# A change to a kernel

A Trainium2 kernel in raw Bass for eight cores. Each change is traced through the code before it is run; then its result is given, and at the end why.

## The inputs

From the reference program:

~~~python
D_MODEL = 2048
BATCH = 1
SEQ = 256
DEPTH = 1
DEC_BATCH = 8
DEC_SEQ = 4
PAST_LEN = 2048
PAGE_SIZE = 128
HEAD_DIM = 128
MLSTM_HEADS = 8
GDN_HEADS = 8
MLSTM_WIDTH = MLSTM_HEADS * HEAD_DIM
GDN_WIDTH = GDN_HEADS * HEAD_DIM
MIX_WIDTH = MLSTM_WIDTH + GDN_WIDTH
CONV_W = 4
N_META = 16
CHUNK = 64
D_FF = -(-8 * D_MODEL // (3 * 256)) * 256
EPS = 1e-6
IN_SIZES = (MLSTM_WIDTH,) * 4 + (MLSTM_HEADS,) * 2 + (GDN_WIDTH,) * 4 + (GDN_HEADS,) * 2
IN_COLS = sum(IN_SIZES)
kernel_name = "hymba_mlstm_gdn_decode_step"
_drawn_inputs = setup_inputs
def setup_inputs(seed: int = 0) -> dict:
    key = jax.random.key(seed)
    ks = jax.random.split(key, 32)
    f32 = jnp.float32
    nrm = lambda k, shape, s: jax.random.normal(k, shape, f32) * s
    gain = lambda k, shape: 1.0 + 0.05 * jax.random.normal(k, shape, f32)
    dt = jnp.exp(jax.random.uniform(ks[20], (DEPTH, GDN_HEADS), f32, np.log(1e-3), np.log(1e-1)))
    return {
        "x_prompt": nrm(ks[0], (BATCH, SEQ, D_MODEL), 1.0),
        "x_sample": nrm(ks[1], (DEC_BATCH, DEC_SEQ, D_MODEL), 1.0),
        "state_mlstm_C": nrm(ks[2], (DEPTH, DEC_BATCH, MLSTM_HEADS, HEAD_DIM, HEAD_DIM), 0.1),
        "state_mlstm_n": nrm(ks[3], (DEPTH, DEC_BATCH, MLSTM_HEADS, HEAD_DIM), 0.5),
        "state_mlstm_m": 2.0 + nrm(ks[4], (DEPTH, DEC_BATCH, MLSTM_HEADS), 1.0),
        "state_gdn_S": nrm(ks[5], (DEPTH, DEC_BATCH, GDN_HEADS, HEAD_DIM, HEAD_DIM), 0.05),
        "state_gdn_conv": nrm(ks[6], (DEPTH, DEC_BATCH, CONV_W - 1, 3 * GDN_WIDTH), 0.5),
        "meta_tokens": nrm(ks[7], (N_META, D_MODEL), 1.0),
        "norm_pre_mix": gain(ks[8], (DEPTH, D_MODEL)),
        "norm_post_mix": gain(ks[9], (DEPTH, D_MODEL)),
        "norm_pre_ffn": gain(ks[10], (DEPTH, D_MODEL)),
        "norm_post_ffn": gain(ks[11], (DEPTH, D_MODEL)),
        "w_in": nrm(ks[12], (DEPTH, D_MODEL, IN_COLS), D_MODEL ** -0.5),
        "mlstm_b_i": nrm(ks[13], (DEPTH, MLSTM_HEADS), 0.1),
        "mlstm_b_f": 3.0 + nrm(ks[14], (DEPTH, MLSTM_HEADS), 0.5),
        "mlstm_norm": gain(ks[15], (DEPTH, MLSTM_HEADS, HEAD_DIM)),
        "gdn_conv_w": nrm(ks[16], (DEPTH, CONV_W, 3 * GDN_WIDTH), CONV_W ** -0.5),
        "gdn_A_log": jnp.log(jax.random.uniform(ks[17], (DEPTH, GDN_HEADS), f32, 1.0, 16.0)),
        "gdn_dt_bias": jnp.log(jnp.expm1(dt)),
        "gdn_norm": gain(ks[18], (DEPTH, GDN_HEADS, HEAD_DIM)),
        "w_out": nrm(ks[19], (DEPTH, MIX_WIDTH, D_MODEL), MIX_WIDTH ** -0.5),
        "w_gate_up": nrm(ks[21], (DEPTH, D_MODEL, 2 * D_FF), D_MODEL ** -0.5),
        "w_down": nrm(ks[22], (DEPTH, D_FF, D_MODEL), D_FF ** -0.5),
    }
def setup_inputs(seed=0):
    import zlib
    import numpy as np
    out = dict(_drawn_inputs(seed))
    spreads = {}
    factors = {}
    for name, (base, spread) in spreads.items():
        noise = np.random.default_rng([zlib.crc32(name.encode()), seed]).standard_normal(out[name].shape)
        drawn = base * np.exp(spread * noise) if base else spread * noise
        out[name] = __import__('jax').numpy.asarray(drawn.astype(out[name].dtype))
    for name, factor in factors.items():
        out[name] = (out[name] * factor).astype(out[name].dtype)
    return out
~~~

## The kernel

This version passes the check below. Parts that the changes do not touch are left out, as marked.

~~~python
from contextlib import ExitStack
import numpy as np
import concourse.bass as bass
from concourse import mybir
F32 = mybir.dt.float32
F32R = mybir.dt.float32r
U8 = mybir.dt.uint8
ALU = mybir.AluOpType
ACT = mybir.ActivationFunctionType
CORES = 8
P = 128
D = 2048
KT = D // P
H = 8
DEC = 4
META, SEQ = 16, 256
NP = META + SEQ
OWN_P = SEQ // CORES
OWN = OWN_P + DEC
TAPS = 4
HALO = TAPS - 1
# ... lines 22 to 24 left out
TP = 3 * P
OWN0 = T - OWN
HQ = HALO + OWN
LO = 64
# ... lines 29 to 36 left out
DVE_LEVELS = 5
SQUARES = -(-T // 32) * 32
LEVELS = 7
# ... lines 40 to 45 stand in the diff
Y_SAMPLE = NP + HALO
B_GB, B_G, B_EG, B_E, B_R, B_IN = 0, T, T + OWN, T + 2 * OWN, T + 2 * OWN + 1, T + 3 * OWN + 1
B_W = B_IN + DEC
K_G, K_EG, K_E, K_R, K_IN = (x - B_G for x in (B_G, B_EG, B_E, B_R, B_IN))
GATE_COLS = 7
# ... lines 51 to 55 left out
def constant_tables():
# ... lines 57 to 59 left out
    cols = {"ident": np.eye(P), "ones": np.ones((P, P)), "mean": np.full((P, P), 1.0 / P)}
# ... lines 61 to 69 left out
    group = np.where(j < OWN_P, 0, np.where(j < OWN, 1, 2))
# ... lines 71 to 100 left out
_, CONST_AT, _, _, _ = constant_tables()
CONST_W = max(b for _, b in CONST_AT.values())
class Steps:
    def __init__(self, sem, names):
        self.sem, self.names, self.done = sem, names.split(), 0
    def at(self, it, name):
        return it * len(self.names) + self.names.index(name) + 1
    def step(self, name):
        assert self.names[self.done % len(self.names)] == name, (name, self.names[self.done % len(self.names)])
        self.done += 1
        return self.sem, 1
def need(eng, *steps):
    for c, it, name in steps:
        if it >= 0:
            eng.wait_ge(c.sem, c.at(it, name))
U_OUT = 8 * H
U_FF = U_OUT + KT
FF_ORDER = [("gu", 0, i) for i in range(8)]
# ... lines 119 to 126 left out
LAST_W = 2048 // LAST_PARTS
UNITS = U_FF + len(FF_ORDER)
OUT_ORDER = [x for h in range(H) for x in (h, H + h)]
# ... lines 130 to 136 stand in the diff
    return u >= U_OUT or u % 8 <= T3
def places(early, late, extra=()):
    where, before, last = [], [], [-1] * early
    turn = list(range(early))
    for u in range(UNITS):
        if u == U_OUT + early:
# ... lines 143 to 151 left out
        last[s] = u
    return where, before
MIX_AT = U_FF + RAW_SLOTS + LATE_RAW
STATES_AT = (MIX_AT + 1, MIX_AT + 2)
RAW_PLACES = RAW_SLOTS + LATE_RAW + 1 + len(STATES_AT)
RAW_AT, RAW_BEFORE = places(RAW_SLOTS, LATE_RAW, (MIX_AT,) + STATES_AT)
RAW_USE = [RAW_AT[:u + 1].count(RAW_AT[u]) for u in range(UNITS)]
HI_AHEAD = HI_SLOTS
SPLIT = [u for u in range(UNITS) if is_split(u)]
# ... lines 161 to 179 stand in the diff
    for x in order:
        if isinstance(x, int):
            n += x
# ... lines 183 to 187 left out
def build_layer(nc, A, O):
    with ExitStack() as ctx:
        def sb(name, shape, dt=F32, c=ctx):
            return c.enter_context(nc.sbuf_tensor(name, shape, dt))
        def sem(name):
            return ctx.enter_context(nc.semaphore(name))
        raw_w = ExitStack()
        raw = [sb(f"raw{i}", [P, 2048], F32, raw_w) for i in range(RAW_SLOTS)]
        raw_w.close()
        wlo = [sb(f"wlo{i}", [P, 2048], F32R) for i in range(RAW_SLOTS)]
        whi = [sb(f"whi{i}", [P, 2048], F32R) for i in range(HI_SLOTS)]
# ... lines 199 to 210 left out
        head_sel = sb("head_sel", [H, H, P], F32, early)
# ... lines 212 to 220 left out
        mix = sb("mix", [P, KT, LO + OWN], F32R)
        cst = sb("cst", [P, CONST_W])
        joins = sb("joins", [P, 2 * LEVELS, T // 2], U8)
        norms = sb("norms", [P, 4 * KT + 2 * H])
# ... lines 225 to 241 left out
        cols = sb("cols", [P, 3, GATE_COLS, H])
        rows_b = sb("rows_b", [H, B_W])
        m_out = sb("m_out", [H, 2])
        def C(name, rows=P):
            a, b = CONST_AT[name]
            return cst[0:rows, a:b]
        ident, ones, mean = C("ident"), C("ones"), C("mean")
# ... lines 249 to 263 left out
        kn, qn, qeg = l_("kn", [P, TP]), l_("qn", [P, OWN]), l_("qeg", [P, OWN])
        dec, dec_own = l_("dec", [P, T]), l_("dec_own", [P, OWN])
        nat, pb, tinv, uinv = (l_(n, [P, TP]) for n in ("nat", "pb", "tinv", "uinv"))
        kh_tok = l_("kh_tok", [P, 4, P])
        vb_tok, wv = l_("vb_tok", [P, 3, P]), l_("wv", [P, 3, P])
        chunk = l_("chunk", [P, 2, P])
        bct = l_("bct", [P, B_W - B_G])
        osq, g_mix, gates_zo, g_gate = l_("osq", [P, OWN]), l_("g_mix", [P, OWN]), l_("gates_zo", [P, 2, OWN]), l_("g_gate", [P, OWN])
# ... lines 272 to 274 left out
        hm, hsq, m_mix = l_("hm", [P, P]), l_("hsq", [P, P]), l_("m_mix", [P, OWN])
# ... lines 276 to 308 left out
        mp = sb("mp", [H, 1])
        m8 = sb("m8", [H, 1])
        a_neg = sb("a_neg", [H, 1])
# ... lines 312 to 318 stand in the diff
        stored, states_out, y_stored, ffn_pads = sem("stored"), sem("states_out"), sem("y_stored"), sem("ffn_pads")
        a_pool = Steps(sem("a_pool"), "eps upad sq0 sq1 once zst zcs pads")
        a_act = Steps(sem("a_act"), "sq2 sq3 uo ln r rc0 rc1 ea abs exp ln1 bexp iexp em eg end wl kh")
        a_dve = Steps(sem("a_dve"), "xn0 xn1 xn2 xn3 ulo gates z0 z1 z2 z3 li0 li1 yf0 yf1 yf2 an lf lb sp lfv lgv bsc gsc c t8 mx ng msc rown it wlp wls ngg kh0 kh1 kh2 kh3"
                      + " gb gown egi nb bc mo joins cols")
        a_pe = Steps(sem("a_pe"), "gates ss rc sel cols")
        ev = Steps(sem("ev"), "t tqq tqs tqz tqm")
        kv = Steps(sem("kv"), "gk gv mk mv")
        n_pe = Steps(sem("n_pe"), "tq")
        n_pool = Steps(sem("n_pool"), "padq pad save saveq samp sampq")
        n_conv = Steps(sem("n_conv"), " ".join(f"c{c}{i}" for c in "qkv" for i in range(TAPS)))
        n_dve = Steps(sem("n_dve"), "kp ks qp qs vp vs")
        n_act = Steps(sem("n_act"), "k1 k2 k3 esq v1 v2 v3")
        lvs = range(1, LEVELS)
        g_pe = Steps(sem("g_pe"), names_in(ROUND, False))
        g_act = Steps(sem("g_act"), "ln rs decx deco z1 z2 z3 vb0 vb1 vb2 osq oln ors mixhi")
        g_dve = Steps(sem("g_dve"), "bct e0 e1 e2 eo kn qn qeg nat qkd u0 t0 p1 t1 u1 kh0 kh1 p2 t2 u2 kh2 kh3 p3 t3 u3 p4 t4 u4 gate p5 t5 u5 p6 u6"
                      " w0 s1 x1 w1 s2 x2 w2 ss sp omul omix mixlo")
        g_pool = Steps(sem("g_pool"), "ui")
        m_pe = Steps(sem("m_pe"), names_in(ROUND, True))
        m_act = Steps(sem("m_act"), "exp v01 v2 absd hsq ln rs mixhi")
        m_dve = Steps(sem("m_dve"), "e0 e1 e2 kw0 kw1 kw2 kw3 pm qi dmax drec h hr cp cn mix mixlo")
        o_act = Steps(sem("o_act"), "rows0 rows2 sq0 sq1 ln r uhi sqx ln2 r2")
        o_dve = Steps(sem("o_dve"), "rows1 rows3 sum zw zr x1 uw ulo sum2 sum3")
        o_pe = Steps(sem("o_pe"), "sel0 sel1 sel2 sel3 ss ss2")
        f_act = Steps(sem("f_act"), "g e l s hi")
        f_dve = Steps(sem("f_dve"), "u a h lo")
        f_pe = Steps(sem("f_pe"), "sel")
        e_act = Steps(sem("e_act"), "rows0 rows2 sq0 sq1 ln r")
        e_dve = Steps(sem("e_dve"), "rows1 rows3 sum zw zr y")
# ... lines 349 to 355 stand in the diff
        def arrival(u, n):
            return (last_in[n], 16) if u == UNITS - 1 else (raw_in[RAW_AT[u]], 16 * RAW_USE[u])
        def split_hi(act, u):
            if HI_BEFORE[u] >= 0:
                act.wait_ge(unit_done, HI_BEFORE[u] + 1)
# ... lines 361 to 384 stand in the diff
            return wlo[RAW_AT[u]][:, a:b]
        def halves(buf, lv, odd, a, n):
            return buf[:, a:a + n].rearrange("p (b two s) -> p b two s", two=2, s=1 << lv)[:, :, odd, :]
# ... lines 388 to 402 left out
        def _(sp):
# ... lines 404 to 406 left out
            for u in range(UNITS):
# ... lines 408 to 413 left out
                if RAW_BEFORE[u] >= 0:
                    sp.wait_ge(unit_done, RAW_BEFORE[u] + 1)
# ... lines 416 to 422 left out
                for n, (a, b) in enumerate(parts_of(u)):
                    sp.dma_start(raw[RAW_AT[u]][:, a:b], src[:, a:b]).then_inc(arrival(u, n)[0], 16)
# ... lines 425 to 438 left out
        def _(pool):
            pool.memset(eps_c[:, 0:1], EPS)
            pool.memset(r_own[:, :], 0.0)
            pool.memset(eps_c[:, 1:2], 1.0).then_inc(*a_pool.step("eps"))
            pool.memset(u_own[:, :, HQ:LO].bitcast(F32), 0.0).then_inc(*a_pool.step("upad"))
            for q in (0, 1):
                need(pool, (a_dve, 0, f"xn{q}"))
                pool.tensor_tensor(four(x_t, q), four(x_t, q), four(x_t, q), ALU.mult).then_inc(*a_pool.step(f"sq{q}"))
            need(pool, (a_pe, 0, "ss"))
            pool.memset(mix[:, :, OWN:LO].bitcast(F32), 0.0).then_inc(*a_pool.step("once"))
            pool.memset(stage[:, :, 0:HALO], 0.0).then_inc(*a_pool.step("zst"))
            pool.memset(cs[:, :, 0:FRONT], 0.0).then_inc(*a_pool.step("zcs"))
            pool.memset(km[:, 0:FRONT], 0.0)
            pool.memset(km[:, T:TP], 0.0)
            pool.memset(vm[:, 0:FRONT], 0.0).then_inc(*a_pool.step("pads"))
# ... lines 454 to 464 left out
            def identities(h):
                need(pool, (g_pe, h - 1, "w2"))
                pool.tensor_tensor(uinv[:, 0:T], C("ident3"), C("ident3"), ALU.mult).then_inc(*g_pool.step("ui"))
# ... lines 468 to 479 left out
            for h in range(H):
                last_rows(h)
                if h:
                    store_states(h - 1)
# ... lines 484 to 492 stand in the diff
            pool.memset(sums2[:, OWN:LO], 0.0)
# ... lines 494 to 500 stand in the diff
                                                         engine=mybir.EngineType.Activation))
            act.dma_start(norms[:, :], A["norms"]).then_inc(norms_in, 16)
            act.dma_start(cst[:, :], A["table"]).then_inc(const_in, 16)
            def runner(own, it):
                def s(name, out, in_, fn, *needs, dep=True, **kw):
                    need(act, *needs)
                    if dep and own.done:
                        act.wait_ge(own.sem, own.done)
# ... lines 509 to 522 left out
            def own_rows(h):
                act.wait_ge(unit_done, 8 * h + T3 + 1)
                need(act, (n_pe, h - 1, "tq"), (a_act, 0, "rc1"))
                runner(ev, h)("t", q_rows[:, :], psum[0:LO + HQ, 2, :], ACT.Copy, dep=False, scale=r_own[0:LO + HQ, :])
            def own_columns(h):
                s = runner(ev, h)
                t = psum[:, 2, 0:4 * HQ].rearrange("p (q t) -> p q t", q=4)
                need(act, (n_pe, h, "tq"), (n_conv, h - 1, "cq3"), (n_pool, h - 1, "sampq"))
                s("tqq", stage_q[:, 0:HALO + OWN_P], t[:, 0, 0:HALO + OWN_P], ACT.Copy, dep=False)
                s("tqs", stage_q[:, 2 * HALO + OWN_P:], t[:, 0, HALO + OWN_P:HQ], ACT.Copy, dep=False)
                need(act, (g_dve, h - 2, "gate"), (m_dve, h - 2, "qi"), (m_pe, h - 2, "num"))
                s("tqz", zo[:, h % 2, :, :], t[:, 1::2, HALO:HQ], ACT.Copy, dep=False)
                s("tqm", qm[:, h % 2, :], t[:, 2, HALO:HQ], ACT.Copy, dep=False, scale=QS)
            def swish(h, c):
                s = runner(n_act, h)
                at = slice(0, YW) if c == "v" else slice(YW, Y_ALL)
                part = lambda t: t[:, :, :].rearrange("p c n -> p (c n)")[:, at]
                s(c + "1", part(sg), part(y), ACT.Exp, (n_conv, h, "cq3"), (n_conv, h, f"c{c}3"), scale=-1.0)
                s(c + "2", part(sg), part(sg), ACT.Ln, bias=one)
                s(c + "3", part(sg), part(sg), ACT.Exp, scale=-1.0)
            def squares_kq(h):
                runner(n_act, h)("esq", sq[:, :], cs[:, 0, :], ACT.Square, (n_dve, h, "qs"), (g_dve, h - 1, "qn"))
# ... lines 545 to 549 left out
            a("bexp", beta[:, 0, :], yf[:, 2, :], ACT.Exp, (a_dve, 0, "lb"))
            own_rows(0)
            a("iexp", rows_b[:, B_IN:B_W], rows_b[:, B_IN:B_W], ACT.Exp, (a_dve, 0, "it"))
            a("em", col_src[:, 6, OWN0:T], m_row[:, OWN0:T], ACT.Exp, (a_dve, 0, "msc"), scale=-1.0)
            a("eg", beta[:, 1, :], g_row[:, :], ACT.Exp, (a_dve, 0, "gsc"))
            a("end", rows_b[:, B_E:B_E + 1], g_row[:, 2 * P - 1:2 * P], ACT.Exp)
# ... lines 556 to 577 stand in the diff
                        todo.pop(0)[1]()
                return go
            for h in range(H):
# ... lines 581 to 583 left out
                b4, b5, b6, b7 = (psum[:, n, :] for n in range(4, 8))
# ... lines 585 to 617 left out
            def half(t, n):
                return t[:, 8 * n:8 * n + 8, :]
            def squares_of_rows(s, rows_at, at, pe_steps):
                for n in (0, 2):
                    if rows_at:
                        act.wait_ge(unit_done, UNITS + n)
# ... lines 624 to 628 left out
            act.wait_ge(unit_done, U_FF)
# ... lines 630 to 637 left out
            for i, (kind, g, j) in enumerate(FF_ORDER):
# ... lines 639 to 644 left out
                if kind == "gu" and j == 7:
                    act.wait_ge(unit_done, u + 1)
# ... lines 647 to 650 left out
                if i in HIDDEN_AT:
# ... lines 652 to 657 left out
                    if gg >= 2:
                        act.wait_ge(unit_done, down_done(gg - 2))
# ... lines 660 to 665 left out
        def _(pe):
            def mm(out, a, b, start=True, stop=True):
                return pe.matmul(out, a, b, start=start, stop=stop, skip_group_check=True)
# ... lines 669 to 688 left out
            def unit_part(h, part):
                i = next(i for i in range(8) if part < DONE[i])
                n, at = 8 * h + i, part - (DONE[i - 1] if i else 0)
                if i <= T3:
                    if at == 0:
                        pe.wait_ge(*lo_of(n))
                    if i == T0 and at == 0:
                        need(pe, (ev, h - 1, "tqm"), (a_dve, 0, "ulo"), (a_act, 0, "uo"), (a_pool, 0, "upad"))
                    for j in (2 * at, 2 * at + 1):
                        k = 4 * (i - T0) + j
                        ins = own_tokens(2, u_own[:, k, :], HQ, n, 512 * j, k == 0, k == KT - 1)
                    if at == 1:
                        ins.then_inc(unit_done, 1)
                    return
                bank = 0 if i in (GK, MK) else 1
                if at == 0:
                    pe.wait_ge(*arrival(n, 0))
                    need(pe, *{GK: [(kv, h - 1, "mk")], GV: [(kv, h - 1, "mv")], MK: [(kv, h, "gk")], MV: [(kv, h, "gv")]}[i])
                for k in (2 * at, 2 * at + 1):
                    ins = all_tokens(psum[:, bank, 0:TU], raw[RAW_AT[n]][:, k * P:k * P + P], k, k == 0, k == KT - 1)
                if at == 7:
                    ins.then_inc(unit_done, 1)
            def transpose_own(h):
                need(pe, (ev, h, "t"))
                for q in range(4):
                    ins = mm(psum[:, 2, q * HQ:q * HQ + HQ], q_rows[:, q * P:q * P + P], C("sel", LO + HQ))
                ins.then_inc(*n_pe.step("tq"))
            def out_part(x, bank):
                u = U_OUT + x
# ... lines 718 to 726 stand in the diff
            for part in range(DONE[T0]):
                unit_part(0, part)
            need(pe, (a_act, 0, "r"))
            for at in (0, LO):
                ins = mm(psum[at:at + HQ, 3, TU:TU + 1], r_all[0:1, TU - HQ:TU], ones[0:1, 0:1])
            ins.then_inc(*a_pe.step("rc"))
            need(pe, (a_dve, 0, "gates"), (a_act, 0, "rc1"))
# ... lines 734 to 740 stand in the diff
            def token_columns():
                need(pe, (a_dve, 0, "bc"), (a_act, 0, "kh"))
                for t in range(3):
                    for q in range(GATE_COLS):
                        c0 = (t * GATE_COLS + q) * H
# ... lines 746 to 752 stand in the diff
                S_in = states[:, h, CN:CNS]
                def ss():
# ... lines 755 to 777 stand in the diff
                        need(pe, (g_dve, h, f"t{lv - 1}"))
                        if lv == LEVELS - 1:
                            for _, s0, n in extents(lv):
                                m = s0 + n // 2
                                ins = mm(b4[n // 2:n, s0 // 2:m - s0 // 2], nat[0:n // 2, m:s0 + n], tinv[0:n // 2, s0:m])
# ... lines 783 to 803 left out
                def w0():
                    need(pe, (g_act, h, "vb2"), (g_dve, h, f"u{LEVELS - 1}"))
                    mm(b5[:, 0:P], uinv[:, 0:P], vb_tok[:, 0, :]).then_inc(*g_pe.step("w0"))
                def s1():
                    need(pe, (g_dve, h, "w0"))
                    mm(b6[:, 0:P], kh_tok[:, 0, :], wv[:, 0, :]).then_inc(*g_pe.step("s1"))
                def x1():
                    need(pe, (g_dve, h, "s1"))
                    mm(b4[:, 0:P], kn[:, P:2 * P], chunk[:, 0, :]).then_inc(*g_pe.step("x1"))
                def w1():
                    need(pe, (g_dve, h, "x1"))
                    mm(b5[:, P:2 * P], uinv[:, P:2 * P], vb_tok[:, 1, :]).then_inc(*g_pe.step("w1"))
                def s2():
                    need(pe, (g_dve, h, "w1"))
                    mm(b6[:, P:2 * P], kh_tok[:, 1, :], wv[:, 1, :]).then_inc(*g_pe.step("s2"))
                def x2():
# ... lines 820 to 822 left out
                    mm(b4[OWN_P:OWN, 0:P], kn[:, OWN0 + OWN_P:T], S_in).then_inc(*g_pe.step("x2"))
                def w2():
                    need(pe, (g_dve, h, "x2"))
                    mm(b5[0:OWN, 2 * P:3 * P], uinv[0:OWN, 2 * P:T], vb_tok[0:OWN, 2, :]).then_inc(*g_pe.step("w2"))
                def o():
# ... lines 828 to 830 left out
                    mm(b4[:, a:a + OWN_P], chunk[:, 1, :], qeg[:, 0:OWN_P], False, False)
                    mm(b4[:, a + OWN_P:a + OWN], S_in, qeg[:, OWN_P:OWN], False, True).then_inc(*g_pe.step("o"))
                def st():
                    mm(b6[:, 2 * P:3 * P], kh_tok[0:OWN, 2, :], wv[0:OWN, 2, :])
                    mm(b6[:, 3 * P:4 * P], kh_tok[0:OWN, 3, :], wv[0:OWN, 2, :]).then_inc(*g_pe.step("st"))
                def ms():
# ... lines 837 to 843 stand in the diff
                def m_sc():
                    need(pe, (ev, h, "tqm"))
                    for t in range(3):
                        ins = mm(b7[0:TILE[t][2], TP + t * OWN:TP + t * OWN + OWN], km[:, tokens(t)], qm[:, h % 2, :])
                    ins.then_inc(*m_pe.step("sc"))
                def m_trv():
# ... lines 850 to 852 left out
                    ins.then_inc(*m_pe.step("trv"))
                def m_num():
                    need(pe, (m_act, h, "v2"), (m_dve, h, "qi"))
                    pe.wait_ge(states_in, 16)
                    for t, _, n in TILE:
                        mm(b7[0:OWN, 0:CN], sc_p[0:n, t, :], v_tok[0:n, t, :], t == 0, False)
                    mm(b7[OWN_P:OWN, 0:CN], qi[:, :], states[:, h, 0:CN], False, True).then_inc(*m_pe.step("num"))
                def m_st():
                    need(pe, (m_dve, h, "h"))
                    for t, _, n in TILE:
# ... lines 863 to 870 stand in the diff
                    steps[f"p{lv}"], steps[f"q{lv}"] = p(lv), q(lv)
                return steps
            for h in range(H):
                last = h == H - 1
                steps, part = round_steps(h), 0
                for x in ROUNDS[h]:
# ... lines 877 to 892 stand in the diff
                    out_part(x, bank)
            def to_channels(bank, counter, act_rows, dve_rows):
                for n in range(4):
                    need(pe, (dve_rows if n % 2 else act_rows, 0, f"rows{n}"))
                    for k in range(4 * n, 4 * n + 4):
                        ins = mm(psum[:, bank + k // 8, (k % 8) * OWN:(k % 8) * OWN + OWN], y_rows[:, k * P:k * P + P], C("sel", LO + OWN)[:, 0:OWN])
                    ins.then_inc(*counter.step(f"sel{n}"))
            def mean_square(bank, counter, name):
                mm(psum[:, bank, 0:OWN], mean, sums[:, :]).then_inc(*counter.step(name))
# ... lines 902 to 912 left out
            for i, (kind, g, j) in enumerate(FF_ORDER):
# ... lines 914 to 922 left out
                else:
                    if j == 0:
                        need(pe, (f_dve, g, "lo"))
                    for n in range(4):
                        if n and u == UNITS - 1:
                            ins.then_inc(unit_done, 1)
                            lo, count = lo_of(u)
                            pe.wait_ge(lo, count + n)
                        ins = own_tokens(4 + n, h_st[:, g % 2, j, :], OWN, u, 512 * n, g == 0 and j == 0, g == FG - 1 and j == 3)
                ins.then_inc(unit_done, 1)
                if i == 1:
                    need(pe, (o_dve, 0, "sum3"))
                    mm(psum[0:LO + OWN, 6, 0:1], sums2[:, :], mean[:, 0:1]).then_inc(*o_pe.step("ss2"))
# ... lines 936 to 941 left out
        def _(dve):
            copy, tt, ts, stt = dve.tensor_copy, dve.tensor_tensor, dve.tensor_scalar, dve.scalar_tensor_tensor
            def runner(own, it):
                def s(name, op, *args, dep=True, **kw):
                    if dep and own.done:
                        dve.wait_ge(own.sem, own.done)
# ... lines 948 to 952 left out
            for q in range(4):
# ... lines 954 to 956 left out
                ins.then_inc(*a_dve.step(f"xn{q}"))
# ... lines 958 to 987 left out
            s0 = slice(T - DEC, T - DEC + 1)
# ... lines 989 to 1009 left out
            def take(h, i):
                dve.wait_ge(unit_done, 8 * h + i + 1)
                s = runner(kv, h)
                if i == GK or i == GV:
                    need(dve, (n_pool, h - 1, "samp"), (a_pool, 0, "zst"))
                    c = i - GK
                    tt(stage[:, c, HALO:HALO + NP], psum[:, c, 0:NP], r_all[:, 0:NP], ALU.mult)
                    s("gk" if i == GK else "gv", tt, stage[:, c, SAMPLE_AT:], psum[:, c, NP:TU], r_all[:, NP:TU], ALU.mult, dep=False)
                elif i == MK:
                    need(dve, (m_pe, h - 1, "sc"), (a_pool, 0, "pads"))
                    s("mk", tt, km[:, FRONT:T], psum[:, 0, 0:TU], r_all[:, :], ALU.mult, dep=False)
                else:
                    need(dve, (m_pe, h - 1, "trv"))
                    s("mv", tt, vm[:, FRONT:T], psum[:, 1, 0:TU], r_all[:, :], ALU.mult, dep=False)
            def convolve(h, c, taps):
                s = runner(n_conv, h)
                ch = "qkv".index(c)
                if c == "q":
                    need(dve, (ev, h, "tqs"), (n_pool, h, "padq"))
                    src, dst, n = stage_q, y[:, Y_OF["q"], 0:HQ], HQ
                else:
                    need(dve, (kv, h, "g" + c), (n_pool, h, "pad"))
                    src, dst, n = stage[:, ch - 1], y[:, Y_OF[c], :], YW
                for i in taps:
                    at = (i * 3 + ch) * H + h
                    w = convw[:, at:at + 1]
                    if i == 0:
                        s(f"c{c}0", ts, dst, src[:, 0:n], w, None, ALU.mult)
                    else:
                        s(f"c{c}{i}", stt, dst, src[:, i:i + n], w, dst, ALU.mult, ALU.add)
# ... lines 1040 to 1045 stand in the diff
                s(c + "s", tt, cs[:, ch, T - DEC:T], y[:, yc, Y_SAMPLE:], sg[:, yc, Y_SAMPLE:], ALU.mult, dep=False)
                if c == "k":
                    yq = Y_OF["q"]
                    s("qp", tt, cs[:, 0, T:T + OWN_P], y[:, yq, 0:OWN_P], sg[:, yq, 0:OWN_P], ALU.mult, dep=False)
                    s("qs", tt, cs[:, 0, T + OWN_P:T + OWN], y[:, yq, OWN_P + HALO:HQ], sg[:, yq, OWN_P + HALO:HQ], ALU.mult, dep=False)
# ... lines 1051 to 1074 stand in the diff
                        todo.pop(0)[1]()
# ... lines 1076 to 1082 stand in the diff
                kept = lambda k, n=OWN: bct[:, k:k + n]
                cap_own = lambda t: C("cap_own")[:, t * OWN:t * OWN + OWN]
                group = lambda n: C("group", OWN)[:, n:n + 1]
                if h == 0:
                    need(dve, (a_pe, 0, "cols"))
# ... lines 1088 to 1096 stand in the diff
                g("kn", tt, kn[:, 0:T], cs[:, 0, 0:T], sq[:, 0:T], ALU.mult, dep=False)
                g("qn", stt, qn[:, :], cs[:, 0, T:T + OWN], QS, sq[:, T:T + OWN], ALU.mult, ALU.mult, dep=False)
                g("qeg", tt, qeg[:, :], qn[:, :], kept(K_EG), ALU.mult)
# ... lines 1100 to 1119 left out
                def evacuate(lv):
# ... lines 1121 to 1123 left out
                    g(f"p{lv}", copy, halves(pb, lv, 0, 0, w), blocks(b4[:, 0:w // 2], lv), dep=False)
                evacuate(1)
                go(before["q1"])
                need(dve, (g_pe, h, "q1"))
# ... lines 1128 to 1140 stand in the diff
                join(3)
                need(dve, (m_pe, h, "sc"), (m_act, h, "exp"))
                for t in range(2):
                    m(f"kw{t}", ts, kw[:, t, :], b7[:, t * P:t * P + P], col(t, 1), None, ALU.mult, dep=False)
# ... lines 1145 to 1194 left out
                need(dve, (m_pe, h, "st"))
                m("cp", copy, p_states[:, h, 0:CN], b7[:, 0:CN], dep=False)
                m("cn", stt, states[:, h, 0:CN], states[:, h, 0:CN], kept(K_IN + DEC - 1, 1), b7[:, CN:2 * CN], ALU.mult, ALU.add, dep=False)
                go(before["ms"])
                need(dve, (g_act, h, "ors"))
# ... lines 1200 to 1206 stand in the diff
                need(dve, (m_act, h, "mixhi"))
                m("mixlo", tt, mix[:, h, LO:LO + OWN], m_mix[:, :], mix[:, h, 0:OWN].bitcast(F32), ALU.subtract, dep=False)
                go(99)
            def sum_squares(s, name, out):
                s(name, dve.tensor_reduce, out, zsq[:, :, :].rearrange("p k t -> p t k"), mybir.AxisListType.X, ALU.add, dep=False)
            o = runner(o_dve, 0)
            dve.wait_ge(unit_done, U_FF)
# ... lines 1214 to 1231 left out
            for i, (kind, g, j) in enumerate(FF_ORDER):
                u = U_FF + i
                if kind == "gu" and j == 7:
                    dve.wait_ge(unit_done, u + 1)
# ... lines 1236 to 1238 left out
                if i in HIDDEN_AT:
                    gg = HIDDEN_AT[i]
                    s = runner(f_dve, gg)
                    by_j = lambda b: psum[:, b, 0:4 * OWN].rearrange("p (j t) -> p j t", j=4)
                    need(dve, (f_act, gg, "s"))
                    s("a", tt, fa[:, :, :], fe[:, :, :], by_j(2), ALU.mult)
# ... lines 1245 to 1251 stand in the diff
                dve.wait_ge(unit_done, UNITS + n)
                e(f"rows{n}", copy, y_rows[:, 512 * n:512 * n + 512], psum[0:LO + OWN, 4 + n, :], dep=False)
            need(dve, (e_act, 0, "sq1"))
# ... lines 1255 to 1262 left out
def lay_out(inputs):
    g = lambda name: np.asarray(inputs[name])
    table, _, joins, scan, head_sel = constant_tables()
# ... lines 1266 to 1268 left out
    for h in range(H):
        c = lambda base: by_tiles(w[:, base + h * P:base + h * P + P])
        mq, mk, mv, mo = (c(i * W1) for i in range(4))
# ... lines 1272 to 1293 left out
    for core in range(CORES):
# ... lines 1295 to 1306 left out
def put_together(results):
    y = [r["y_t"].transpose(1, 0, 2).reshape(D, OWN).T for r in results]
    C = lambda s: s[:, :, 0:P].transpose(1, 0, 2)
    n = lambda s: s[:, :, P].T
    S = lambda s: s[:, :, CN:].transpose(1, 0, 2)
    conv = lambda c: c.transpose(3, 1, 2, 0).reshape(HALO, 3 * W1)
    last = results[-1]
# ... lines 1314 to 1329 left out
~~~

## The check

Each version is built for the chip and then run in the instruction-level simulator with its race detector on. The run must end, and the outputs must be finite and agree with the reference within bounds. A version can fail by a data race, a semaphore race, a deadlock, NaN or inf, wrong values, a read of memory that it has not written, or a refusal by the build. The simulator fills memory that was never written with NaN and refuses most reads of bytes that still belong to an earlier tile. The race detector takes semaphore waits and drains, with what follows from them, as order. Queue order serves between TensorE's matmuls and transposes, except in the row-tile case below; on another engine it does not order a compute instruction's write after an earlier compute instruction's read, whatever the distance. It also counts as data races, when nothing orders them, two engines on one PSUM bank and 32-partition quadrant, reads included; two matmuls from different row tiles of one tiling mode into one bank and quadrant; and two Pool instructions in which different Q7 cores both read or both write the same 16 partitions, the cores being counted from each operand's start partition. A wait on an engine's compute instruction covers its earlier compute instructions. Most reads of SBUF or PSUM bytes last written under another tensor's name are refused, padding included.

## Change 1, to the kernel above

~~~diff
--- before.py
+++ after.py
@@ -40,6 +40,7 @@
 TILE = [(0, 0, P), (1, P, P), (2, 2 * P, OWN)]
 CN = P + 1
 CNS = CN + P
+TRO = 300
 STAGE_W = HALO + NP + HALO + DEC
 SAMPLE_AT = HALO + NP + HALO
 YW = STAGE_W - HALO
@@ -130,7 +131,6 @@
 T0, T3, GK, GV, MK, MV = 0, 3, 4, 5, 6, 7
 DONE = [2, 4, 6, 8, 16, 24, 32, 40]
 TQ_AT = 10
-OWN_ROUND = DONE[MV] - DONE[GV]
 RAW_SLOTS, HI_SLOTS = 8, 4
 LATE_RAW = 3
 def is_split(u):
@@ -161,19 +161,12 @@
 HI_COUNT = {u: n + 1 for n, u in enumerate(SPLIT)}
 HI_AT = {u: n % HI_SLOTS for n, u in enumerate(SPLIT)}
 HI_BEFORE = {u: SPLIT[n - HI_SLOTS] if n >= HI_SLOTS else -1 for n, u in enumerate(SPLIT)}
-def lo_by_pool(u):
-    return u == UNITS - 4 or U_OUT <= u < U_OUT + KT - 2 and (u - U_OUT) % 3 != 1
-LO_COUNT = {}
-_n = {True: 0, False: 0}
-for _u in SPLIT:
-    _n[lo_by_pool(_u)] += 1
-    LO_COUNT[_u] = _n[lo_by_pool(_u)]
-POOL_PIECES = 4
+LO_COUNT = HI_COUNT
 ROUND = ["bc", "ss", 2, "kk", "trk", 2, "p1", 1, "q1", 2, "p2", 1, "q2", 3, "p3", 1, "q3", "trv", "m_trk", "m_sc", 2,
          "p4", 1, "q4", 3, "p5", 1, "q5", "m_trv", 2, "p6", 1, "q6", "m_num", 2,
          "w0", 1, "s1", 1, "x1", 2, "w1", 1, "s2", 1, "x2", 2, "w2", 1, "o", "st", "m_st", 2, "ms", "m_tro", 99]
 FIRST_ROUND = ["cols"] + ROUND
-LAST_ROUND = [2 * x if isinstance(x, int) and n > ROUND.index("q4") else x for n, x in enumerate(ROUND)]
+LAST_ROUND = [x + (x + 1) // 2 if isinstance(x, int) else x for x in ROUND]
 ROUNDS = [FIRST_ROUND] + [ROUND] * (H - 2) + [LAST_ROUND]
 def parts_before(order):
     n, found = 0, {}
@@ -312,7 +305,7 @@
         psum = ctx.enter_context(nc.psum_tensor("psum", [P, 8, 512], F32))
         raw_in = [sem(f"raw_in{i}") for i in range(RAW_PLACES)]
         last_in = [sem(f"last_in{i}") for i in range(LAST_PARTS)]
-        hi_done, lo_pool, lo_dve, unit_done = sem("hi_done"), sem("lo_pool"), sem("lo_dve"), sem("unit_done")
+        hi_done, lo_done, unit_done = sem("hi_done"), sem("lo_done"), sem("unit_done")
         x_in = [sem(f"x_in{i}") for i in range(4)]
         norms_in, const_in, small_in, joins_in, gates_in, states_in, x_own_in = (sem(n) for n in (
             "norms_in", "const_in", "small_in", "joins_in", "gates_in", "states_in", "x_own_in"))
@@ -349,7 +342,7 @@
         e_pe = Steps(sem("e_pe"), "sel0 sel1 sel2 sel3 ss")
         block = ctx.enter_context(nc.Block())
         def lo_of(u):
-            return (lo_pool if lo_by_pool(u) else lo_dve), LO_COUNT[u]
+            return lo_done, LO_COUNT[u]
         def parts_of(u):
             w = LAST_W if u == UNITS - 1 else 2048
             return [(a, a + w) for a in range(0, 2048, w)]
@@ -361,24 +354,17 @@
             for n, (a, b) in enumerate(parts_of(u)):
                 act.wait_ge(*arrival(u, n))
                 act.activation(whi[HI_AT[u]][:, a:b], raw[RAW_AT[u]][:, a:b], ACT.Copy).then_inc(hi_done, 1)
-        def split_lo_pool(pool, u):
-            pool.wait_ge(hi_done, HI_COUNT[u])
-            w = 2048 // POOL_PIECES
-            for a in range(0, 2048, w):
-                ins = pool.tensor_tensor(wlo[RAW_AT[u]][:, a:a + w], raw[RAW_AT[u]][:, a:a + w], whi[HI_AT[u]][:, a:a + w].bitcast(F32),
-                                         ALU.subtract)
-            ins.then_inc(lo_pool, 1)
         def split_lo(eng, u):
             for n, (a, b) in enumerate(parts_of(u)):
                 eng.wait_ge(hi_done, HI_COUNT[u] + n)
                 eng.tensor_tensor(wlo[RAW_AT[u]][:, a:b], raw[RAW_AT[u]][:, a:b], whi[HI_AT[u]][:, a:b].bitcast(F32),
-                                  ALU.subtract).then_inc(lo_dve, 1)
+                                  ALU.subtract).then_inc(lo_done, 1)
         def split_half(dve, u, half):
             dve.wait_ge(hi_done, HI_COUNT[u])
             at = slice(1024 * half, 1024 * half + 1024)
             ins = dve.tensor_tensor(wlo[RAW_AT[u]][:, at], raw[RAW_AT[u]][:, at], whi[HI_AT[u]][:, at].bitcast(F32), ALU.subtract)
             if half:
-                ins.then_inc(lo_dve, 1)
+                ins.then_inc(lo_done, 1)
         def w_hi(u, a, b):
             return whi[HI_AT[u]][:, a:b]
         def w_lo(u, a, b):
@@ -484,9 +470,6 @@
                 if h + 1 < H:
                     cached_rows(h + 1)
                     identities(h + 1)
-            for u in range(U_OUT, U_FF):
-                if lo_by_pool(u):
-                    split_lo_pool(pool, u)
             need(pool, (g_dve, H - 1, "mixlo"), (m_dve, H - 1, "mixlo"), (g_act, H - 1, "mixhi"), (m_act, H - 1, "mixhi"))
             store_states(H - 1)
             pool.memset(u2[:, :, OWN:LO].bitcast(F32), 0.0)
@@ -494,7 +477,6 @@
             pool.memset(h_st[:, :, :, OWN:LO].bitcast(F32), 0.0).then_inc(ffn_pads, 1)
             need(pool, (n_pool, H - 1, "sampq"))
             pool.dma_start(O["conv"], conv_out[:, :, :, :]).then_inc(stored, 16)
-            split_lo_pool(pool, UNITS - 4)
         @block.scalar
         def _(act):
             act.add_instruction(mybir.InstLoadActFuncSet(name=nc.get_next_instruction_name(), act_func_set_id=EXP_LN_SET,
@@ -556,22 +538,22 @@
             a("wl", col_src[:, 1, 0:T], col_src[:, 1, 0:T], ACT.Exp, (a_dve, 0, "wls"))
             a("kh", col_src[:, 5, 0:T], col_src[:, 5, 0:T], ACT.Exp, (a_dve, 0, "kh3"))
             own_columns(0)
+            split_hi(act, 8)
+            split_hi(act, 9)
             swish(0, "k")
             squares_kq(0)
+            split_hi(act, 10)
+            swish(0, "v")
+            split_hi(act, 11)
             def filling(h):
                 hi = lambda g, i: (lambda: split_hi(act, 8 * g + i))
-                todo = [(5, lambda: swish(h, "v"))]
-                if h == 0:
-                    todo += [(0, hi(1, 0))]
+                todo = []
                 if h + 1 < H:
-                    todo += [(1, hi(h + 1, 1)), (2, hi(h + 1, 2)), (6, hi(h + 1, 3)), (DONE[T3] + OWN_ROUND, lambda: own_rows(h + 1)),
-                             (OWN_ROUND + TQ_AT + 1, lambda: own_columns(h + 1)), (36, lambda: swish(h + 1, "k")),
-                             (99, lambda: squares_kq(h + 1))]
-                if h + 2 < H:
-                    todo += [(25, hi(h + 2, 0))]
-                if h + 1 == H:
-                    todo += [(2 + 4 * x, lambda x=x: split_hi(act, U_OUT + x)) for x in range(HI_AHEAD)]
-                    todo += [(OWN_ROUND + 4 * i + 4, lambda i=i: split_hi(act, U_OUT + i + HI_AHEAD)) for i in range(KT - 2)]
+                    todo += [(6, hi(h + 2, 0)), (9, hi(h + 2, 1)), (21, hi(h + 2, 2)), (27, hi(h + 2, 3)), (DONE[T3], lambda: own_rows(h + 1)),
+                             (TQ_AT + 1, lambda: own_columns(h + 1)), (20, lambda: swish(h + 1, "k")), (24, lambda: squares_kq(h + 1)),
+                             (28, lambda: swish(h + 1, "v"))]
+                else:
+                    todo += [(4 * x - 12, lambda x=x: split_hi(act, U_OUT + x)) for x in range(HI_AHEAD, KT + 2)]
                 todo.sort(key=lambda x: x[0])
                 def go(n):
                     while todo and todo[0][0] <= n:
@@ -718,9 +700,7 @@
                 if bank == 0:
                     pe.wait_ge(*lo_of(u))
                 h = x // 2
-                need(pe, (g_dve, h, "mixlo"), (m_dve, h, "mixlo"), (kv, H - 1, "mv"), (a_pool, 0, "once"))
-                if bank == 3:
-                    need(pe, (g_dve, H - 1, "kh3"))
+                need(pe, (g_dve, h, "mixlo"), (m_dve, h, "mixlo"), (kv, H - 1, "mv"), (ev, H - 1, "tqm"), (a_pool, 0, "once"))
                 ins = own_tokens(bank, mix[:, OUT_ORDER[x], :], OWN, u, 512 * bank, x == 0, x == KT - 1)
                 if bank == 3:
                     ins.then_inc(unit_done, 1)
@@ -734,7 +714,7 @@
             for q in range(4):
                 ins = mm(psum[0:H, 3 + q, 0:TU], ident[0:4 * H, q * H:q * H + H], gates[:, :])
             ins.then_inc(*a_pe.step("sel"))
-            for part in range(DONE[T0], DONE[GV]):
+            for part in range(DONE[T0], DONE[MV]):
                 if part == TQ_AT:
                     transpose_own(0)
                 unit_part(0, part)
@@ -746,7 +726,7 @@
                         ins = mm(psum[:, 7, c0:c0 + H], col_src[:, q, t * P:t * P + P], ident[0:H, 0:H])
                 ins.then_inc(*a_pe.step("cols"))
             def round_steps(h):
-                b3, b4, b5, b6, b7 = (psum[:, n, :] for n in range(3, 8))
+                b4, b5, b6, b7 = (psum[:, n, :] for n in range(4, 8))
                 PT, UT = 0, T // 2
                 tile = lambda t: slice(t * P, t * P + P)
                 tokens = lambda t: slice(t * P, t * P + TILE[t][2])
@@ -755,23 +735,23 @@
                     need(pe, (n_act, h, "esq"), (g_dve, h - 1, "omul"), (a_dve, 0, "cols"))
                     mm(b4[:, 0:T + OWN], ones, sq[:, :]).then_inc(*g_pe.step("ss"))
                 def bc():
-                    need(pe, (g_dve, h - 1, "kh3"), (a_dve, 0, "egi"), (a_act, 0, "kh"))
+                    need(pe, (g_dve, h - 1, "w2"), (a_dve, 0, "egi"), (a_act, 0, "kh"))
                     pe.wait_ge(small_in, 16 * SMALL)
-                    mm(b3[:, 0:B_W], head_sel[:, h, :], rows_b[:, :]).then_inc(*g_pe.step("bc"))
+                    mm(b5[:, 0:B_W], head_sel[:, h, :], rows_b[:, :]).then_inc(*g_pe.step("bc"))
                 def kk():
                     need(pe, (g_dve, h, "qn"))
                     for t, s0, n in TILE:
                         mm(b4[0:n, s0:s0 + n], kn[:, tokens(t)], kn[:, s0:s0 + n])
                     mm(b4[0:OWN, T:T + OWN], kn[:, tokens(2)], qn[:, :]).then_inc(*g_pe.step("kk"))
                 def trv():
-                    need(pe, (n_dve, h, "vs"), (m_dve, h - 1, "mix"))
+                    need(pe, (n_dve, h, "vs"), (g_dve, h, "kh3"))
                     for t, s0, n in TILE:
                         ins = pe.transpose(b5[0:n, tile(t)], cs[:, 1, s0:s0 + n], ident)
                     ins.then_inc(*g_pe.step("trv"))
                 def trk():
                     need(pe, (g_dve, h, "kn"), (g_dve, h, "eo"))
                     for t, s0, n in TILE:
-                        ins = pe.transpose(b3[0:n, tile(t)], kn[:, s0:s0 + n], ident)
+                        ins = pe.transpose(b5[0:n, tile(t)], kn[:, s0:s0 + n], ident)
                     ins.then_inc(*g_pe.step("trk"))
                 def p(lv):
                     def go():
@@ -837,7 +817,7 @@
                     need(pe, (g_act, h, "osq"))
                     mm(b4[:, P + 2 * OWN:P + 3 * OWN], mean, osq[:, :]).then_inc(*g_pe.step("ms"))
                 def m_trk():
-                    need(pe, (kv, h, "mk"), (m_dve, h - 1, "cn"), (a_dve, 0, "cols"))
+                    need(pe, (kv, h, "mk"), (m_dve, h - 1, "mix"), (a_dve, 0, "cols"))
                     for t, s0, n in TILE:
                         ins = pe.transpose(b7[0:n, tile(t)], km[:, s0:s0 + n], ident)
                     ins.then_inc(*m_pe.step("trk"))
@@ -863,8 +843,8 @@
                         mm(b7[:, 0:CN], kw[0:n, t, :], v_tok[0:n, t, :], t == 0, t == 2)
                     mm(b7[:, CN:2 * CN], kw[0:OWN, 3, :], v_tok[0:OWN, 2, :]).then_inc(*m_pe.step("st"))
                 def m_tro():
-                    need(pe, (m_dve, h, "hr"))
-                    pe.transpose(b5[:, 0:OWN], hm[0:OWN, :], ident[0:OWN, 0:OWN]).then_inc(*m_pe.step("tro"))
+                    need(pe, (m_dve, h, "cn"))
+                    pe.transpose(b7[:, TRO:TRO + OWN], hm[0:OWN, :], ident[0:OWN, 0:OWN]).then_inc(*m_pe.step("tro"))
                 steps = dict(cols=token_columns, ss=ss, bc=bc, kk=kk, trv=trv, trk=trk, w0=w0, s1=s1, x1=x1, w1=w1, s2=s2, x2=x2, w2=w2, o=o, st=st, ms=ms,
                              m_trk=m_trk, m_sc=m_sc, m_trv=m_trv, m_num=m_num, m_st=m_st, m_tro=m_tro)
                 for lv in lvs:
@@ -877,16 +857,13 @@
                     if not isinstance(x, int):
                         steps[x]()
                         continue
-                    for part in range(part, min(part + x, OWN_ROUND + 4 * (KT - 2) if last else DONE[MV])):
-                        n = part - OWN_ROUND
-                        if n < 0:
-                            unit_part(h, DONE[GV] + part)
-                        elif last:
-                            out_part(n // 4, n % 4)
+                    for part in range(part, min(part + x, 4 * (KT - 2) if last else DONE[MV])):
+                        if last:
+                            out_part(part // 4, part % 4)
                         else:
-                            if n == TQ_AT:
+                            if part == TQ_AT:
                                 transpose_own(h + 1)
-                            unit_part(h + 1, n)
+                            unit_part(h + 1, part)
                         part += 1
             for x in (KT - 2, KT - 1):
                 for bank in range(4):
@@ -1040,6 +1017,8 @@
             def silu(h, c):
                 s = runner(n_dve, h)
                 need(dve, (n_act, h, c + "3"))
+                if c == "v":
+                    need(dve, (g_pe, h - 1, "trv"))
                 ch = "kv".index(c)
                 yc = Y_OF[c]
                 s(c + "p", tt, cs[:, ch, FRONT:FRONT + NP], y[:, yc, 0:NP], sg[:, yc, 0:NP], ALU.mult, dep=False)
@@ -1051,24 +1030,30 @@
             convolve(0, "q", range(TAPS))
             take(0, GK)
             convolve(0, "k", range(TAPS))
+            split_lo(dve, 8)
+            take(0, GV)
             silu(0, "k")
+            split_lo(dve, 9)
+            convolve(0, "v", range(TAPS))
+            split_lo(dve, 10)
+            take(0, MK)
+            silu(0, "v")
+            split_lo(dve, 11)
+            take(0, MV)
             def filling(h):
                 lo = lambda g, i, half: (lambda: split_half(dve, 8 * g + i, half))
                 conv = lambda g, c, taps: (lambda: convolve(g, c, taps))
-                todo = [(0, lambda: take(h, GV)), (4, conv(h, "v", (0, 1))), (5, conv(h, "v", (2, 3))), (11, lambda: take(h, MK)),
-                        (11, lambda: silu(h, "v")), (18, lambda: take(h, MV))]
-                if h == 0:
-                    todo += [(2, lo(1, 0, 0)), (2, lo(1, 0, 1))]
+                todo = []
                 if h + 1 < H:
-                    todo += [(7, lo(h + 1, 1, 0)), (8, lo(h + 1, 1, 1)), (12, lo(h + 1, 2, 0)), (15, lo(h + 1, 2, 1)),
-                             (19, lo(h + 1, 3, 0)), (21, lo(h + 1, 3, 1)), (30, conv(h + 1, "q", range(TAPS))),
-                             (32, lambda: take(h + 1, GK)), (33, conv(h + 1, "k", (0, 1))), (34, conv(h + 1, "k", (2, 3))),
-                             (99, lambda: silu(h + 1, "k"))]
-                if h + 2 < H:
-                    todo += [(28, lo(h + 2, 0, 0)), (29, lo(h + 2, 0, 1))]
-                if h + 1 == H:
-                    todo += [(max(OWN_ROUND, OWN_ROUND + 4 * (x - HI_AHEAD) + 5), lambda x=x: split_lo(dve, U_OUT + x))
-                            for x in range(KT + 2) if not lo_by_pool(U_OUT + x)]
+                    todo += [(8, lo(h + 2, 0, 0)), (10, lo(h + 2, 0, 1)), (11, lo(h + 2, 1, 0)), (13, lo(h + 2, 1, 1)),
+                             (22, lo(h + 2, 2, 0)), (24, lo(h + 2, 2, 1)), (31, lo(h + 2, 3, 0)), (34, lo(h + 2, 3, 1)),
+                             (14, conv(h + 1, "q", range(TAPS))), (17, lambda: take(h + 1, GK)), (18, conv(h + 1, "k", (0, 1))),
+                             (19, conv(h + 1, "k", (2, 3))), (23, lambda: silu(h + 1, "k")), (25, lambda: take(h + 1, GV)),
+                             (26, conv(h + 1, "v", (0, 1))), (27, conv(h + 1, "v", (2, 3))), (30, lambda: silu(h + 1, "v")),
+                             (33, lambda: take(h + 1, MK)), (99, lambda: take(h + 1, MV))]
+                else:
+                    todo += [(4 * x - 11 + 2 * half, lambda x=x, half=half: split_half(dve, U_OUT + x, half))
+                             for x in range(HI_AHEAD, KT + 2) for half in range(2)]
                 todo.sort(key=lambda x: x[0])
                 def go(n):
                     while todo and todo[0][0] <= n:
@@ -1076,7 +1061,7 @@
                 return go
             for h in range(H):
                 go, before = filling(h), parts_before(ROUNDS[h])
-                b3, b4, b6, b7 = (psum[:, n, :] for n in (3, 4, 6, 7))
+                b4, b5, b6, b7 = (psum[:, n, :] for n in (4, 5, 6, 7))
                 g, m = runner(g_dve, h), runner(m_dve, h)
                 PT, UT = 0, T // 2
                 col = lambda t, q, rows=P: cols[0:rows, t, q, h:h + 1]
@@ -1088,9 +1073,9 @@
                     a("cols", copy, cols[:, :, :, :].rearrange("p t q h -> p (t q h)"), psum[:, 7, 0:3 * GATE_COLS * H])
                     need(dve, (a_dve, 0, "cols"))
                 need(dve, (g_pe, h, "bc"))
-                g("bct", copy, bct[:, :], b3[:, B_G:B_W], dep=False)
+                g("bct", copy, bct[:, :], b5[:, B_G:B_W], dep=False)
                 for t, s0, n in TILE:
-                    g(f"e{t}", stt, dec[:, s0:s0 + n], b3[:, s0:s0 + n], col(t, 2), C("cap_strict")[:, s0:s0 + n], ALU.add, ALU.min, dep=False)
+                    g(f"e{t}", stt, dec[:, s0:s0 + n], b5[:, s0:s0 + n], col(t, 2), C("cap_strict")[:, s0:s0 + n], ALU.add, ALU.min, dep=False)
                 g("eo", stt, dec_own[:, :], kept(K_G), col(2, 2), cap_own(2), ALU.add, ALU.min)
                 go(before["ss"])
                 need(dve, (g_act, h, "rs"), (g_pool, h, "ui"))
@@ -1128,13 +1113,13 @@
                 join(1)
                 need(dve, (g_pe, h, "trk"))
                 for t in range(2):
-                    g(f"kh{t}", ts, kh_tok[:, t, :], b3[:, t * P:t * P + P], col(t, 5), None, ALU.mult, dep=False)
+                    g(f"kh{t}", ts, kh_tok[:, t, :], b5[:, t * P:t * P + P], col(t, 5), None, ALU.mult, dep=False)
                 evacuate(2)
                 go(before["q2"])
                 need(dve, (g_pe, h, "q2"))
                 join(2)
                 for t in (2, 3):
-                    g(f"kh{t}", ts, kh_tok[0:OWN, t, :], b3[0:OWN, 2 * P:3 * P], col(2, 5, OWN), group(t - 2), ALU.mult, ALU.mult, dep=False)
+                    g(f"kh{t}", ts, kh_tok[0:OWN, t, :], b5[0:OWN, 2 * P:3 * P], col(2, 5, OWN), group(t - 2), ALU.mult, ALU.mult, dep=False)
                 evacuate(3)
                 go(before["q3"])
                 need(dve, (g_pe, h, "q3"))
@@ -1200,7 +1185,7 @@
                 g("omul", stt, g_mix[:, :], b4[:, P + OWN:P + 2 * OWN], norms[:, 4 * KT + H + h:4 * KT + H + h + 1], osq[:, :], ALU.mult, ALU.mult, dep=False)
                 g("omix", tt, g_mix[:, :], g_mix[:, :], g_gate[:, :], ALU.mult)
                 need(dve, (m_pe, h, "tro"))
-                m("mix", stt, m_mix[:, :], psum[:, 5, 0:OWN], norms[:, 4 * KT + h:4 * KT + h + 1], gates_zo[:, 1, :], ALU.mult, ALU.mult, dep=False)
+                m("mix", stt, m_mix[:, :], b7[:, TRO:TRO + OWN], norms[:, 4 * KT + h:4 * KT + h + 1], gates_zo[:, 1, :], ALU.mult, ALU.mult, dep=False)
                 go(before["m_tro"] + 4)
                 need(dve, (g_act, h, "mixhi"))
                 g("mixlo", tt, mix[:, H + h, LO:LO + OWN], g_mix[:, :], mix[:, H + h, 0:OWN].bitcast(F32), ALU.subtract, dep=False)
@@ -1245,7 +1230,7 @@
                     s("h", tt, fh[:, :, :], fa[:, :, :], by_j(3), ALU.mult)
                     need(dve, (f_act, gg, "hi"))
                     s("lo", tt, h_st[:, gg % 2, :, LO:LO + OWN], fh[:, :, :], h_st[:, gg % 2, :, 0:OWN].bitcast(F32), ALU.subtract)
-                if u + HI_AHEAD < UNITS and not lo_by_pool(u + HI_AHEAD):
+                if u + HI_AHEAD < UNITS:
                     split_lo(dve, u + HI_AHEAD)
             e = runner(e_dve, 0)
             for n in (1, 3):
~~~

### Trace

**Step 1. Hunks in order.**
- `TRO = 300`: a column in PSUM bank 7.
- `OWN_ROUND` goes.
- `lo_by_pool` and `POOL_PIECES` go; `LO_COUNT = HI_COUNT`. `LAST_ROUND` is stretched.
- `lo_pool`/`lo_dve` become `lo_done`; `split_lo_pool` and both Pool call sites go.
- ACT: units 8 to 11 are split before round 0, and `filling` works one head further ahead.
- `out_part`: the `kh3` wait goes, `(ev, H-1, "tqm")` comes.
- PE prologue runs all 40 parts of head 0.
- `bc` and `trk` move from bank 3 to bank 5; waits of `bc`, `trv`, `m_trk`, `m_tro` change; `m_tro` moves from bank 5 to bank 7.
- PE round loop: `unit_part(h+1, part)` or `out_part(part//4, part%4)`.
- DVE: `silu` v waits for `trv` of h-1; new prologue and `filling`; reads follow to b5 and b7; FF splits are all on DVE.

**Step 2. Does one low-half count match?** `LO_COUNT[u]` is the position in `SPLIT` plus one. Only DVE increments `lo_done`. Prologue order is 8, 9, 10, 11. Round h takes 8(h+2)+0..3 at 8/10, 11/13, 22/24, 31/34, incrementing on the second half only. At h=6, 8·8+i is `U_OUT+i`, i=0..3; round 7 takes x=4..17. Each increment stands in `SPLIT` order. UNITS-4 now falls under `u + HI_AHEAD < UNITS`. Units `U_FF+2` and `U_FF+3` belong to left-out lines, and the x range still ends at 17, as the removed loop's did. The last unit has piecewise increments, and PE waits `count + n`. One incrementing engine, with every increment on a compute instruction, leaves no semaphore race here.

**Step 3. High slots.** Unit 8(h+2)+i reuses the slot of 8(h+1)+i, so `split_hi` waits for that unit. Those finish after parts 2, 4, 6, 8 of round h; thresholds are 6, 9, 21, 27. In round 7, x waits for x-4, finished after 4x-12 parts, exactly its threshold. The low half uses 4x-11 and 4x-9, and PE needs it at part 4x. The raw/wlo pair of an early slot is likewise free once the unit eight back is done.

**Step 4. Part counts.** In a normal round: ss 0, kk 2, p1 4, q1 5, p2 7, q2 8, p3 11, q3 and trv 12, p4 14, q4 15, p5 18, q5 19, p6 21, q6 22, w0 24, s1 25, x1 26, w1 28, s2 29, x2 30, w2 32, o 33, ms 35. The last round reaches 56 at o, exactly 4·14 parts.

**Step 5. Can PE stall on kv?** MK starts at part 24, needing `gk` of h+1; DVE's `take` GK has threshold 17 and runs by the p5/q5 region, before w0. MV starts at part 32, needing `gv`, threshold 25. The part lies after x2, while w2 is served later. GK at part 8 needs `mk` of h, taken in round h-1 (33); `mv` of h comes from its `go(99)`. PE emits all 40 parts there, so that wait ends.

**Step 6. Prologue cycle?** PE blocks at part 24 until `gk(0)`. DVE reaches it after `convolve(0,"q")`, which needs `tqs`; ACT gives that after `kh` and `transpose_own(0)` at part 10. Neither needs part 24. ACT runs hi 8, hi 9, swish k, squares, hi 10, swish v, hi 11. DVE runs conv k, lo 8, GV, silu k, lo 9, conv v, lo 10, MK, silu v, lo 11, MV. Each ACT wait (`k3` taps, `qs`, `v3` taps) has its DVE producer before the DVE wait that follows. Step-name orders, `esq` before `v1` included, satisfy the assertions.

**Step 7. Bank 5.** `bc(h)` waits for `w2` of h-1, the last DVE read. For h=0, `egi` and `kh` cover the gate reads of banks 3 to 6. `trk` waits for `eo`, after e0 to e2 and `bct`. `trv` overwrites it after `kh3`, which reads b5. DVE issues `kh3` before `evacuate(3)`, so PE's q3 side already depends on that region: no cycle. `w0` waits for `vb2`. PE never writes bank 5 beside a reader in the printed lines.

**Step 8. Bank 7.** Columns 300 to 336 lie inside 512 and above 2·CN=258. `m_tro` waits for `cn`, the last read of the state sums, and `hr`, which writes hm, is an earlier m_dve step. DVE reads for `mix` after `tro`, and `m_trk` of h+1 now waits for `mix`. The transpose clears written bits, but no group is open there. `cn` is issued before DVE waits for `tro`, so no circular wait.

**Step 9. Banks 0 to 3 in the last round.** Part 0 starts bank 0 after `mv`, part 2 bank 2 after `tqm` of head 7. Bank 3 has no round user left, so the lost `kh3` wait guards nothing; early `rc` and gate readers are long finished. x≤13 needs `mixlo` of head ≤6.

**Step 10. Buffers rewritten earlier.** DVE write after DVE read needs a wait.
- cs channel 0, `silu(h+1,"k")` at 23: `kn`/`qn` are covered since `qeg` keeps `dep=True` and waits g_dve.
- cs channel 1 at 30: PE reads in `trv(h)`, guarded by the new wait; its threshold 30 is past 12.
- y: `qs(h)` reaches DVE again through esq, ss, rs; `vs(h)` through trv and `m_pe sc`.
- stage: `convolve(h+1,"q")` waits on all earlier n_conv steps before GK and GV write. Pool's read is covered by `samp`.
- sg: swish waits for taps issued after the previous head's silu.
- sq: waits for `qn`.
- km after `sc`, vm after `trv` of m_pe.

**Step 11. ACT against DVE.** ACT: swish k 20, squares 24, swish v 28. DVE: conv k 18/19, silu k 23, conv v 26/27, silu v 30. In threshold order each producer precedes its consumer. ACT's `go` calls and DVE lines 1145-1194 are left out, so how hsq and `hr` interleave cannot be traced. The Pool helper bodies are also left out; `identities(h+1)` waits for `w2(h)`, but `cached_rows(h+1)` stands ahead of it, so padq is available at 14.

**Step 12. Weighing.** No printed line gives a race or wrong value. The riskiest new access is bank 5 shared by `bc`, `trk` and `trv`, closed by `need(pe, (n_dve, h, "vs"), (g_dve, h, "kh3"))` with `eo` and `w2`. The remaining risk is a deadlock in the unseen ACT/DVE interleave, then a race on an unseen overlay. The forecast is a pass.

Verdict before the run: it passes the check (chance of passing: 77 in 100).

### Result

The version passed the check. It also gave the right result on a Trainium2 chip.

## Why change 1 passed

A near version failed with a data race:

~~~text
PsumBankConflict: PSUM bank conflict (core 0): DVE READ(psum) and the earlier PE WRITE(psum) both use PSUM bank 7, partitions 0-31, and nothing orders them: the earlier instruction is PE instruction #327 and engine DVE is only synchronized with PE instructions through #321.
Prior Instruction I-2580 :  PE Matmult wait:S[m_dve]>=13 out=[dt.float32@psum_set+3884:[[4096, 128], [1, 36]]] in=[dt.float32@cst_set:[[1117, 36], [1, 36]], dt.float32@hm_set:[[128, 36], [1, 128]]] start_tensor_calc=True stop_tensor_calc=True is_transpose=True tile_size=(64, 128) tile_position=(0, 0)  update:S[m_pe]++1
[cut]
~~~

From that version to this one:

~~~diff
--- before.py
+++ after.py
@@ -844,5 +844,5 @@
                     mm(b7[:, CN:2 * CN], kw[0:OWN, 3, :], v_tok[0:OWN, 2, :]).then_inc(*m_pe.step("st"))
                 def m_tro():
-                    need(pe, (m_dve, h, "hr"))
+                    need(pe, (m_dve, h, "cn"))
                     pe.transpose(b7[:, TRO:TRO + OWN], hm[0:OWN, :], ident[0:OWN, 0:OWN]).then_inc(*m_pe.step("tro"))
                 steps = dict(cols=token_columns, ss=ss, bc=bc, kk=kk, trv=trv, trk=trk, w0=w0, s1=s1, x1=x1, w1=w1, s2=s2, x2=x2, w2=w2, o=o, st=st, ms=ms,
~~~

`m_tro` is the place where this could most easily have broken. It used to write `b5`, where `(m_dve, h, "hr")` was enough. It now writes columns 300 to 335 of bank 7, and `cp` and `cn` still read columns 0 to 257 of that bank.

`hr` is step 13 of `m_dve`, `cp` is 14 and `cn` is 15. The near version's wait `S[m_dve]>=13` therefore released the transpose while both reads could be pending. Its output offset 3884 is 7·512 + 300. DVE had waited only for `st`, so it knew of PE through #321 (likely the last `m_st` matmul), and #327 was unordered. The message does not name the reader; it is likely `cp` or `cn`.

Waiting for `cn` covers both reads. DVE then waits for `tro` before `mix` reads bank 7, and the next head's `m_trk` waits for `mix`. There is no cycle, because `cn` is issued before DVE waits for `tro`.

The deciding rule comes from the message and from the Trainium skill's PSUM page: two engines may not use one bank and quadrant at once, even in disjoint columns. The page calls this a hardware error, so the near version risked harm on a chip (not run).

The trace in hindsight. The forecast was right. Step 8 decided it: it placed columns 300 to 336 above 258, named `cn` as the last read of the state sums, and followed `tro`, `mix` and `m_trk`.

Step 5 is false where it says "w2 is served later". `w2` is issued once parts 0 to 31 are out, so it comes before part 32.

Step 12 ranked bank 5 as riskiest, while the near version broke in bank 7. Steps 2, 10 and 11 rested partly on left-out lines, and the claim in step 11 that `padq` is available guesses at the body of `cached_rows`. The pass settles step 12's doubts about an ACT/DVE deadlock and an unseen overlay race for the simulator run. The chip run gave the right result separately.

To carry over: when a result moves into a PSUM bank that another engine still reads, check that the writer waits for the last read of the whole bank and quadrant, or that the reads still to come wait for the write; a wait merely for its own operand, where it does not cover that last read, or disjoint columns, is not enough.
